# A change to a kernel

A Trainium2 kernel in raw Bass. Each change is traced through the code before it is run; then its result is given, and at the end why.

## The inputs

From the reference program:

~~~python
D_MODEL = 1024
BATCH = 1
SEQ = 256
DEPTH = 1
D_MIX = D_MODEL
GLA_HEADS = 4
GLA_DV = (D_MIX // 2) // GLA_HEADS
GLA_DK = GLA_DV // 2
GLA_LOWRANK = 16
GLA_TAU = 16.0
GLA_CHUNK = 16
ATT_HEADS = 8
ATT_HD = (D_MIX - GLA_HEADS * GLA_DV) // ATT_HEADS
DILATIONS = ((128, 1), (512, 4), (2048, 16))
ATT_BLOCK = 128
N_GROUPS = 4
EXPERTS_PER_GROUP = 8
N_EXPERTS = N_GROUPS * EXPERTS_PER_GROUP
TOP_K = 2
D_FF_EXPERT = 512
MOE_BLOCK = 128
EPS = 1e-6
GLA_QK = GLA_HEADS * GLA_DK
GLA_V = GLA_HEADS * GLA_DV
ATT_W = ATT_HEADS * ATT_HD
IN_SIZES = (GLA_QK, GLA_QK, GLA_V, GLA_V, GLA_LOWRANK, ATT_W, ATT_W, ATT_W)
IN_SPLITS = tuple(sum(IN_SIZES[:i + 1]) for i in range(len(IN_SIZES) - 1))
IN_COLS = sum(IN_SIZES)
CTX_LEN = 256
GRID_W = 64
CHUNK = 64
HG_DK = 128
HG_HEADS = D_MODEL // HG_DK
HG_DV = D_MODEL // HG_HEADS
HG_FDIM = HG_HEADS * HG_DK
HG_VDIM = HG_HEADS * HG_DV
ML_HEADS = 4
ML_DV = D_MODEL // ML_HEADS
ML_DK = ML_DV // 2
ML_QKDIM = ML_HEADS * ML_DK
def setup_inputs(seed=0):
    out = dict(first_inputs(seed))
    for name, value in second_inputs(seed + 1).items():
        if name != "x":
            out[name + "_2"] = value
    return out
def setup_inputs(seed=0):
    import zlib
    import numpy as np
    out = dict(_drawn_inputs(seed))
    spreads = {}
    factors = {'router_group_b': 6.566,
     'router_expert_b': 3.429,
     'ctx_2': 2.771,
     'b_ada_2': 2.693,
     'norm1_g_2': 8.0,
     'norm2_g_2': 11.787,
     'hg_lb_logits_2': 6.852,
     'hg_norm_g_2': 8.0,
     'ml_conv_b_2': 64.0,
     'ml_norm_g_2': 44.694,
     'b_group_2': 20.003,
     'b_router_2': 46.504,
     'final_norm_g_2': 7.995,
     'ml_conv_w_2': 6.702}
    for name, (base, spread) in spreads.items():
        noise = np.random.default_rng([zlib.crc32(name.encode()), seed]).standard_normal(out[name].shape)
        drawn = base * np.exp(spread * noise) if base else spread * noise
        out[name] = jnp.asarray(drawn.astype(out[name].dtype))
    for name, factor in factors.items():
        out[name] = (out[name] * factor).astype(out[name].dtype)
    return out
~~~

## The kernel

This version passes the check below. Parts that the changes do not touch are left out, as marked.

~~~python
from contextlib import ExitStack, contextmanager
import concourse.bass as bass
from concourse import mybir
ALU = mybir.AluOpType
ACT = mybir.ActivationFunctionType
AX_X = mybir.AxisListType.X
F32 = mybir.dt.float32
I32 = mybir.dt.int32
U8 = mybir.dt.uint8
P = 128
D = 1024
T = 256
TT = T // P
KD = D // P
EPS = 1e-6
BANK = 512
LEVELS = (1, 2, 4, 8, 16, 32, 64)
GH, GDK, GDV, GLR = 4, 64, 128, 16
AH, AHD = 8, 64
HH, HDK, HDV = 8, 128, 128
MH, MDK, MDV = 4, 128, 256
GRID_W = 64
CONV_W = 5
NE, NG, EPG = 32, 4, 8
FF = 512
KF = FF // P
SLOTS = 32
# ... lines 28 to 30 left out
        self.sem, self.n = sem, 0
# ... lines 32 to 41 left out
def phase(c, tag):
    nc, sems = c.nc, []
    with ExitStack() as st:
        def sb(name, shape, dt=F32):
            return st.enter_context(nc.sbuf_tensor(tag + name, shape, dt))
        def sem(name):
            if name in FRESH.get(tag, ()):
                return c.fresh[tag + name]
            sems.append(nc.alloc_semaphore(tag + name))
            return sems[-1]
# ... lines 52 to 58 left out
    c.ring = sb("weight_ring", [P, 6, KD * FF])
    c.h = sb("residual", [P, TT, D])
# ... lines 61 to 73 left out
    c.ps = stack.enter_context(nc.psum_tensor("ps", [P, 8, BANK], F32))
# ... lines 75 to 86 left out
    c.S = c.states[:, 0:2 * D].rearrange("p (d n) -> p d n", d=2)
# ... lines 88 to 119 left out
def piece(c, slot, n=FF, k=KD):
    return c.ring[:, slot, 0:k * n].rearrange("p (k n) -> p k n", k=k)
def load_one(c, sp, sems, u, which, W, e=None, third=None):
    e = bass.ds(u, 1) if e is None else e
    slot = 3 * u + which
    if which == 2:
        src = W[2][0, e].rearrange("o (p k) f -> p o (k f)", k=KF)
    else:
        src = W[which][0, e].rearrange("o (p k) f -> p o (k f)", k=KD)
    dst = c.ring[:, slot, :] if u < 2 else third[:, which, :]
    sp.dma_start(dst.rearrange("p (o n) -> p o n", o=1), src).then_inc(sems[slot], 16)
# ... lines 131 to 141 left out
def mixer1(c, t, mod):
    nc, ps, h = c.nc, c.ps, c.h
    with phase(c, "m1_") as (st, sb, sem):
# ... lines 145 to 147 left out
        nT = sb("nT", [P, KD, T])
        sq = sb("sq", [P, D])
        cols = sb("cols", [P, 3 * KD])
        gcol, mc = cols[:, 0:KD], cols[:, KD:].rearrange("p (r k) -> p k r", r=2)
        stat = sb("stat", [P, 2, 16])
# ... lines 153 to 172 left out
        cnt, add = (home[x].rearrange("p (t n) -> p t n", t=TT) for x in ("cnt", "add"))
# ... lines 174 to 202 left out
        dist, part = Mf[:, 0:T].bitcast(I32), Mf[:, T:2 * T].bitcast(I32)
# ... lines 204 to 207 left out
        s_zero, s_ident, s_iota, s_dist, s_AT0 = (sem(x) for x in ("half_made", "ident_made", "iota_made", "dist_made", "AT_zeroed"))
        s_sq, s_stat, s_rstd = sem("squares"), sem("stat"), sem("rstd")
# ... lines 210 to 567 left out
        def _(act):
# ... lines 569 to 589 left out
            def take(j):
# ... lines 591 to 597 left out
                elif kind == "N":
                    dst = {3: gr, 4: gv, 5: av}[x][:, i, :]
# ... lines 600 to 631 left out
            for g, (it, jt, half) in enumerate(PT_GROUPS):
                act.wait_ge(s_PT, g + 1)
                hs = slice(half * 4, half * 4 + 4)
                dst = PT1[:, hs, :] if jt else PT0[:, hs, it * P:(it + 1) * P]
# ... lines 636 to 660 left out
            for tt in range(TT):
                act.activation(cjunk, xc[:, tt, :].rearrange("p (x n) -> p x n", x=2), ACT.Square,
                               accum_out=hstat[:, 0, 4 + tt:5 + tt]).then_inc(s_csq, 1)
# ... lines 664 to 671 left out
            def squares(g):
                tile, half = divmod(g, 2)
                act.wait_ge(s_h, g + 1 + (g == 3))
                act.activation(hjunk[tile][:, half * 512:half * 512 + 512], h[:, tile, half * 512:half * 512 + 512], ACT.Square,
                               accum_out=hstat[:, 0, g:g + 1]).then_inc(s_hsq, 1)
# ... lines 677 to 847 left out
def context(c, t, sb, sem, nT, sq, wide, kw):
    ps = c.ps
# ... lines 850 to 875 left out
    half = c.ctx_w
# ... lines 877 to 880 left out
    V = big[:].rearrange("p (t d) -> p t d", t=TT)
# ... lines 882 to 886 left out
    XW = T + 2
# ... lines 888 to 906 left out
    s_xt, s_n, s_raw, s_g, s_mv, s_rows = (sem("ctx_" + a) for a in ("x_tr", "nT", "raw", "gates", "moved", "rows_in"))
# ... lines 908 to 911 left out
    def sp_half(sp, v):
        g, second = unit(v)
# ... lines 914 to 918 left out
    def sp_step(sp, i):
        for v in range(2, HALVES):
            if STEP[v - 2] + 2 == i:
                g, second = unit(v - 2)
# ... lines 923 to 938 left out
    def act_rows(act):
        act.wait_ge(s_gm, 2)
        for b in range(4):
            act.wait_ge(s_xt, b + 1)
            for k in (2 * b, 2 * b + 1):
                ins = act.activation(nT[:, k, :], ps[:, b, (k % 2) * T:(k % 2 + 1) * T], ACT.Identity,
                                     scale=mcol[:, 0, k:k + 1], bias=c.modc[:, 1, k:k + 1])
# ... lines 946 to 969 left out
    def pe_early(pe, i, last=False):
# ... lines 971 to 1012 left out
    def pe_main(pe, i):
# ... lines 1014 to 1018 left out
        g, second = unit(v)
# ... lines 1020 to 1055 left out
    def act_early(act, i, last=False):
# ... lines 1057 to 1066 left out
        for what, g, r in late if last else early[i]:
            a = units[g][1]
            if what == "hf_tr":
                act.wait_ge(s_fill[6 + r], nth[what, g, r, 6 + r])
                act.activation(kdT[r].rearrange("p x t n -> p (x t n)"), ps[:, 6 + r, :], ACT.Copy).then_inc(s_take[6 + r], 1)
            elif what == "C":
                for d in range(2):
                    act.wait_ge(s_fill[6 + d], nth[what, g, r, 6 + d])
                    act.activation(c.C[:, d, 2 * a + r, :], ps[:, 6 + d, 0:VW], ACT.Copy).then_inc(s_take[6 + d], 1)
            elif what == "states":
                d, h0 = a // 2, 4 * (a % 2) + 2 * r
                act.wait_ge(s_fill[6 + r], nth[what, g, r, 6 + r])
                act.activation(c.S[:, d, h0 * P:(h0 + 2) * P], ps[:, 6 + r, 0:2 * P], ACT.Copy).then_inc(s_take[6 + r], 1)
# ... lines 1080 to 1083 left out
    def act_main(act, i):
# ... lines 1085 to 1088 left out
        g, second = unit(at_step[i])
# ... lines 1090 to 1114 left out
        link = lambda ins: c.vch(dve, ins)
        link(dve.memset(Vm[:, :, :, MDV:VW], 1.0))
        dve.memset(Xc, 0.0).then_inc(s_pad, 1)
    def dve_step(dve, i):
        link = lambda ins: c.vch(dve, ins)
# ... lines 1120 to 1164 left out
        if i in at_step and unit(at_step[i])[1] and units[unit(at_step[i])[0]][0] in ("mk", "hf"):
# ... lines 1166 to 1169 left out
            if kind == "mk":
                for j in range(2):
                    ch = 2 * a + j
                    src, dst = Xc[:, j * XW:j * XW + T + 4], Kc[g][:, j, :]
# ... lines 1174 to 1204 left out
def moe(c, t, w, last):
    nc, ps, h = c.nc, c.ps, c.h
    with phase(c, w["tag"]) as (st, sb, sem):
# ... lines 1208 to 1215 left out
        if last:
            free = h[:].rearrange("p t d -> p (t d)")
            wide, frow = free[:, 0:D].rearrange("p (v n) -> p v n", v=8), free[:, D:2 * D]
            srow, wrow = (free[:, a:a + 2 * T].rearrange("p (a n) -> p a n", a=2) for a in (0, 2 * T))
            cmp = frow[0:1, 0:(MAXBLK - NE) * NE].rearrange("p (b e) -> p b e", e=NE)
            tri = c.mask_x[:].rearrange("p l n -> p (l n)").bitcast(F32)[:, 0:P]
            more = sb("fifth_down", [P, KD * FF])
        else:
            kw = h[:].rearrange("p t d -> p (t d)").rearrange("p (d t n) -> p d t n", d=2, t=TT)
            frow = c.ctx_w[:, 0, 0:D]
            wide, srow, wrow = sb("wide", [P, 8, P]), sb("srow", [P, 2, T]), sb("wrow", [P, 2, T])
            cmp = c.ctx_big[0:1, 0:(MAXBLK - NE) * NE].rearrange("p (b e) -> p b e", e=NE)
            tri = sb("tri", [P, P])
            more = sb("fourth_down", [P, KD * FF])
        route = sb("routing", [P, 2 * T])
        Gw2, GwT = route[:, 0:T], route[:, T:2 * T]
        pos_ps, pos0_ps, tot_ps = ps[:, 6, 0:2 * NE], ps[:, 6, 256:256 + TT], ps[:, 7, 256:256 + NE]
        by_expert = lambda a, b: route[:, a * NE:b * NE].rearrange("p (t e) -> p t e", e=NE)
        em, pos, etmp, both = by_expert(0, 2), by_expert(6, 8), by_expert(12, 14), by_expert(14, 16)
# ... lines 1235 to 1237 left out
        if SETS == 3:
            nT, sq = third[:, 1, 0:KD * T].rearrange("p (k n) -> p k n", k=KD), third[:, 0, 0:D]
        else:
            nT = sb("nT", [P, KD, T])
            sq = sb("sq", [P, D])
        stat = sb("stat", [P, 2, 4])
        part = sb("stat_part", [P, TT, 2])
        RW = 2 * NE
        gl, el = lg[:, 0, :, 0:NG], lg[:, 1]
        ie = sb("iota_e", [P, NE])
        ip_i = sb("iota_p_i", [P, 1], I32)
# ... lines 1249 to 1258 left out
        slot = sb("slot", [P, 2, TT])
# ... lines 1260 to 1264 left out
        base = sb("base", [P, NE])
# ... lines 1266 to 1269 left out
        sp_ = sb("slot_of_partition", [P, 1])
        Gt = sb("Gt", [P, TT, SLOTS])
        Gtmp = sb("Gtmp", [P, TT, SLOTS])
        xg = sb("xg", [P, KD, SLOTS])
        xT = sb("xT", [P, KD, SLOTS])
        act_g = sb("act_g", [P, P])
        g = sb("g", [P, KF, 32])
        gT = sb("gT", [P, KF, 32])
        y = sb("y", [P, 256])
        raw_T = None if last else c.ring[:, 4, 0:KD * (T + 1)].rearrange("p (k n) -> p k n", k=KD)
        x = context(c, t, sb, sem, nT, sq, wide, kw) if "context" in w else None
        s_frow, s_frt, s_fr, s_gm = sem("final_row_in"), sem("final_row_spread"), sem("final_row_ready"), sem("gate_in")
        s_first, s_uph, s_tot = [sem(f"first_half_in{j}") for j in range(2)], sem("half_up_done"), sem("totals_done")
        s_sq, s_stat, s_rstd, s_n = sem("squares"), sem("stat"), sem("rstd"), sem("normed")
        s_tr, s_nTa, s_nTd, s_lg, s_lgtk = sem("tr"), sem("nT_even"), sem("nT_odd"), sem("lg_done"), sem("lg_taken")
        s_gd, s_ge, s_vd, s_ve, s_iota, s_ie = (sem(x) for x in ("gdiff", "gexp", "vdiff", "vexp", "iota", "iota_experts"))
        s_hot, s_pos, s_slot, s_rows, s_rtk = (sem(x) for x in ("hot", "pos_done", "slots", "rows_done", "rows_taken"))
        s_hot0, s_pos0 = sem("first_hot"), sem("first_pos_done")
        s_table = sem("block_table")
        sems = w["sems"]
        s_w1, s_w3, s_w2 = sems[0:3 * SETS:3], sems[1:3 * SETS:3], sems[2:3 * SETS:3] + sems[3 * SETS:]
        s_half = [sem(f"second_half_in{j}") for j in range(4)]
        downs = [c.ring[:, 2, :], c.ring[:, 5, :]] + ([third[:, 2, :]] if SETS == 3 else []) + [c.states[:, 0:KD * FF]]
        downs.append(more[:])
        ROW_AT, ROW_IN = (5, 4) if last else (STATIC - 1, STATIC - 2)
        AGAIN = (0, 1, 3) if SETS == 2 else (2, 0, 1)
        down_at = lambda i: i if i < len(downs) else AGAIN[(i - len(downs)) % len(AGAIN)]
        DOWN_AFTER = {2: 4, 3: 5, 5: 6, 6: 7, 7: 8, 8: 9, 9: 10} if SETS == 2 else {}
        DOWN_AFTER.update(((i, i) for i in range(11, STATIC)) if SETS == 2 else
                          ((i, {3: 6, 5: 5}.get(i, i + 1)) for i in range(3, STATIC - 1) if i != 4))
# ... lines 1300 to 1302 left out
        s_up, s_gather, s_comb, s_xm, s_down = (sem(x) for x in (
            "up_done", "gather_done", "combine_done", "x_scaled", "down_done"))
        s_silu, s_xg, s_y = sem("silu_done"), sem("x_transposed"), sem("y_taken")
        s_g, s_gT, s_Gt, s_xT, s_Gw = (sem(x) for x in ("g_ready", "gT_ready", "Gt_ready", "xT_ready", "Gw_ready"))
# ... lines 1307 to 1313 stand in the diff
        acc = lambda tt, a, b: ps[:, a:b, tt * 256:(tt + 1) * 256]
        def count(eng):
# ... lines 1316 to 1319 left out
        def _(sp):
            def load_down(i):
                e = bass.ds(i, 1)
                sp.dma_start(downs[down_at(i)].rearrange("p (o n) -> p o n", o=1),
                             W[2][0, e].rearrange("o (p k) f -> p o (k f)", k=KF)).then_inc(s_w2[down_at(i)], 16)
            def load_expert(i):
                u, e, done = i % SETS, bass.ds(i, 1), i - SETS + 1
                if done == 1:
                    for half in range(2):
                        sp.wait_ge((s_uph, s_up)[half], 1)
                        cs = slice(half * KD * FF // 2, (half + 1) * KD * FF // 2)
                        for which in range(2):
                            sp.dma_start(c.ring[:, which, cs].rearrange("p (o n) -> p o n", o=1),
                                         W[which][0, e].rearrange("o (p k) f -> p o (k f)", k=KD)[:, :, cs]).then_inc((s_first, sems)[half][which], 16)
                else:
                    sp.wait_ge(s_up, done)
                    load_one(c, sp, sems, u, 0, W, e, third)
                    load_one(c, sp, sems, u, 1, W, e, third)
                if i in DOWN_AFTER:
                    later = DOWN_AFTER[i]
                    sp.wait_ge(s_down, max(j for j in range(later) if down_at(j) == down_at(later)) + 1)
                    load_down(later)
            if mod is not None:
# ... lines 1343 to 1347 left out
            for i in range(SETS, STATIC):
                load_expert(i)
                if x is not None:
                    x.sp_step(sp, i)
            def load_last(u, e, done):
                sp.wait_ge(s_up, done)
                for half in range(2):
                    cs = slice(half * KD * FF // 2, (half + 1) * KD * FF // 2)
                    for which in range(2):
                        sp.dma_start(c.ring[:, 3 * u + which, cs].rearrange("p (o n) -> p o n", o=1),
                                     W[which][0, e].rearrange("o (p k) f -> p o (k f)", k=KD)[:, :, cs]).then_inc((sems[3 * u + which], s_half[2 * u + which])[half], 16)
                sp.wait_ge(s_down, done)
                load_one(c, sp, sems, u, 2, W, e)
            pairs = count(sp)
            er = sp.alloc_register(w["tag"] + "expert")
            def expert_of(i):
                sp.load(er, eid_i[0:1, bass.ds(i, 1)])
                return bass.ds(sp.snap(er), 1)
            with sp.Fori(0, pairs) as q:
                for u in range(2):
                    load_last(u, expert_of(2 * q + (STATIC + u)), 2 * q + (STATIC + u - 1))
# ... lines 1369 to 1375 stand in the diff
                sp.wait_ge(s_up, 2 * pairs + STATIC)
                for p in (0, 1, 3):
                    m2_load(c, sp, t, p)
                sp.wait_ge(s_down, 2 * pairs + STATIC)
                m2_load(c, sp, t, 2)
# ... lines 1381 to 1398 stand in the diff
            pool.tensor_tensor(c.gain2[:, 0, :], c.gain2[:, 0, :], c.gain2[:, 1, :], ALU.mult).then_inc(s_rgain, 1)
            pool.wait_ge(s_sum, 2)
            link(pool.tensor_scalar(c.rowb[:, 0:TT], stat[:, 0, 0:TT], 1.0 / D, EPS, ALU.mult, ALU.add))
            link(pool.tensor_scalar(stat[:, 1, 2:4], c.rowb[:, 0:TT], EPS, None, ALU.mult))
            pool.wait_ge(s_out, 2)
            link(pool.tensor_scalar(stat[:, 0, 2:4], stat[:, 0, 2:4], 1.0 / D, None, ALU.mult))
            link(pool.tensor_tensor(stat[:, 1, 2:4], stat[:, 1, 2:4], stat[:, 0, 2:4], ALU.add))
            link(pool.tensor_tensor(c.hsq[:], stat[:, 1, 2:4], c.neg_half[:, 0:TT], ALU.pow))
        @block.tensor
        def _(pe):
            def residual(ms=range(4)):
                for m in ms:
                    mm = pe.matmul(ps[:, m, :].rearrange("p (t n) -> p t n", t=TT), c.ident[:], h[:, :, m * 256:(m + 1) * 256],
                              start=True, stop=False, skip_group_check=True)
                if ms[-1] == 3:
                    mm.then_inc(s_comb, 1)
            def first_positions():
                pe.wait_ge(s_hot0, 1)
                pe.wait_ge(s_iota, 1)
# ... lines 1418 to 1425 left out
            def gather():
                for tt in range(TT):
                    for j in range(4):
                        mm = pe.matmul(ps[32 * j:32 * j + 32, 5, 0:256], Gt[:, tt, :], n[:, tt, j * 256:(j + 1) * 256],
                                       start=(tt == 0), stop=(tt == TT - 1))
                mm.then_inc(s_gather, 1)
            def combine():
                for tt in range(TT):
                    for m in range(4):
                        r = slice(32 * m, 32 * m + 32)
                        mm = pe.matmul(ps[:, m, tt * 256:(tt + 1) * 256], GwT[r, tt * P:(tt + 1) * P], y[r, :],
                                       start=False, stop=False, skip_group_check=True)
                mm.then_inc(s_comb, 1)
# ... lines 1439 to 1450 stand in the diff
            if x is not None:
# ... lines 1452 to 1458 stand in the diff
                w13 = here[:, 0:2, :].rearrange("p w (k f) -> p w k f", k=KD)
                known = isinstance(i, int)
                down = down_at(i) if known else u
                w2 = downs[down].rearrange("p (k f) -> p k f", k=KF)
                pe.wait_ge(s_xT, i + 1)
                pe.wait_ge(s_g, i + 1)
                for k in range(KD):
                    if known and k == 0:
# ... lines 1467 to 1471 left out
                    elif looped and k == 0:
                        pe.wait_ge(s_w1[u], 16 * q + (16 * (LOOPED // SETS) + 16))
                        pe.wait_ge(s_w3[u], 16 * q + (16 * (LOOPED // SETS) + 16))
                    elif not known and not looped and k % 4 == 0:
                        if k == 0:
# ... lines 1477 to 1482 stand in the diff
                        mm = pe.matmul(ps[32 * j:32 * j + 32, 4, 0:256].rearrange("p (w f) -> p w f", w=2),
                                       xT[:, k, :], w13[:, :, k, j * P:(j + 1) * P],
                                       start=(k == 0), stop=(k == KD - 1))
                    if known and i == 0 and k == KD // 2 - 1:
                        mm.then_inc(s_uph, 1)
                    if known and i == 0 and k == 5:
# ... lines 1489 to 1508 stand in the diff
                        x.pe_main(pe, i)
                pe.wait_ge(s_gT, i + 1)
                pe.wait_ge(s_xg, i + 2)
                if looped:
                    pe.wait_ge(s_w2[down], 16 * q + 16 * down_nth(LOOPED + u))
                else:
                    pe.wait_ge(s_w2[down], 16 * down_nth(i) if known else 16 * q + (16 * down_uses(u) + 16))
                for j in range(KF):
                    for m in range(4):
                        mm = pe.matmul(ps[32 * m:32 * m + 32, 5, 0:256], gT[:, j, :],
                                       w2[:, j, m * 256:(m + 1) * 256], start=(j == 0), stop=(j == KF - 1))
                mm.then_inc(s_down, 1)
                if x is not None and second:
                    x.pe_taken(pe)
                    residual()
                    pe.wait_ge(s_Gw, 1)
                    combine()
# ... lines 1526 to 1529 left out
                if known and i == ROW_AT:
                    pe.wait_ge(s_rows, 1)
                    pe.wait_ge(s_rtk, 2)
                    if x is not None:
                        x.pe_ended(pe)
                    pe.wait_ge(s_frow, 16)
                    for half in range(2):
                        pe.matmul(ps[:, 6 + half, :], c.ones[0:1, :], frow[0:1, 512 * half:512 * half + 512], start=True, stop=True).then_inc(s_frt, 1)
# ... lines 1538 to 1547 left out
            pe.wait_ge(s_Gw, 2 * pairs + STATIC)
            pe.wait_ge(s_y, 2 * pairs + (STATIC + 1))
            combine()
            if not last:
                for m in range(4):
                    pe.wait_ge(s_end, m + 1)
# ... lines 1554 to 1567 left out
        def _(act):
            for tt in range(TT):
                act.activation(n[:, tt, :], h[:, tt, :], ACT.Copy, scale=c.hsq[:, tt:tt + 1]).then_inc(s_n, 1)
# ... lines 1571 to 1577 left out
            act.activation(act_g[:], c.ones[:], gated).then_inc(s_y, 1)
            def expert(i):
                known = isinstance(i, int)
                act.wait_ge(s_up, i + 1)
                act.wait_ge(s_g, i + 1)
                if mod is None or known and i == 0:
                    act.wait_ge(s_y, i + 1)
                act.activation(act_g[:], ps[:, 4, 0:P], gated).then_inc(s_silu, 1)
                if x is not None and known:
                    x.act_early(act, i)
                def take_y():
                    act.wait_ge(s_down, i + 1)
                    if not known or i:
                        act.wait_ge(s_comb, i + 1)
                    act.activation(y[:], ps[:, 5, 0:256], ACT.Copy).then_inc(s_y, 1)
                second = known and i == 1
# ... lines 1594 to 1598 left out
                if mod is None and not second:
                    take_y()
                if known and i == ROW_IN:
                    act.wait_ge(s_table, 1)
                    act.dma_start(frow[0:1, :], t[w["fg"]].rearrange("(o d) -> o d", o=1)).then_inc(s_frow, 16)
                if known and i == ROW_AT:
                    act.wait_ge(s_frt, 2)
                    for half in range(2):
                        act.activation(frow[:, 512 * half:512 * half + 512], ps[:, 6 + half, :], ACT.Copy).then_inc(s_fr, 1)
# ... lines 1608 to 1610 left out
            with act.Fori(0, pairs) as q:
                for u in range(2):
                    expert(2 * q + (STATIC + u))
# ... lines 1614 to 1620 stand in the diff
                    act.wait_ge(s_htr, m + 1)
                    for k in (2 * m, 2 * m + 1):
                        act.activation(raw_T[:, k, 0:T], ps[:, 4 + m, (k % 2) * T:(k % 2 + 1) * T], ACT.Copy,
                                       scale=c.gain2[:, 0, k:k + 1]).then_inc(s_raw, 1)
                for tt in range(TT):
                    act.activation(nT[:, 4 * tt:4 * tt + 4, :], acc(tt, 0, 4), ACT.Square, accum_out=stat[:, 0, tt:tt + 1]).then_inc(s_sum, 1)
        @block.vector
        def _(dve):
# ... lines 1629 to 1636 stand in the diff
                else:
                    dve.tensor_tensor(xT[:], xg[:], by_k(gain), ALU.mult).then_inc(s_xm, 1)
                    dve.wait_ge(s_xm, j + 1)
# ... lines 1640 to 1644 left out
            for tt in range(TT):
                dve.scalar_tensor_tensor(lg[:, :, tt, :], two(ps[:, 5, tt * RW:(tt + 1) * RW]), c.hsq[:, tt:tt + 1], two(c.rowb[:]),
                                         ALU.mult, ALU.add).then_inc((s_g, s_lgtk)[tt], 1)
            dve.wait_ge(s_lgtk, 1)
            dve.wait_ge(s_g, 1)
            wide_of = lambda x, m: x[:, :, None].to_broadcast([P, TT, m])
            row_of = lambda x, m: x[:, None, 0:m].to_broadcast([P, TT, m])
            def below(dst, vals, bound, m):
# ... lines 1653 to 1665 left out
            dve.tensor_tensor(hot0, hot0, slot[:, 1, :], ALU.mult).then_inc(s_hot0, 1)
# ... lines 1667 to 1673 left out
            ins.then_inc(s_Gt, 1)
# ... lines 1675 to 1683 left out
            dve.wait_ge(s_Gt, 1)
# ... lines 1685 to 1688 left out
            link(dve.tensor_reduce(topi[:], etmp[:], AX_X, ALU.min))
            dve.tensor_tensor(hot[:, 0], row_of(ies, NE), wide_of(topi, NE), ALU.is_equal)
            link(at_index(em, topi, pos))
# ... lines 1692 to 1698 stand in the diff
                    ins = dve.tensor_scalar(Gt[:, tt, :], ie[:], pos[:, tt, e:e + 1], both[:, tt, e:e + 1], ALU.is_equal, ALU.mult)
                ins.then_inc(s_Gt, 1)
            dve.wait_ge(s_pos, 1)
# ... lines 1702 to 1704 left out
            link(dve.tensor_scalar(nblk[:], tot_ps, float(SLOTS - 1), float(SLOTS), ALU.add, ALU.max))
            link(dve.tensor_copy(nblk_i[:], nblk[:]))
            link(dve.tensor_scalar(nblk_i[:], nblk_i[:], SLOTS.bit_length() - 1, None, ALU.logical_shift_right))
            link(dve.tensor_scalar(nblk[:], nblk_i[:], 1.0, None, ALU.subtract))
            def slots():
                link(dve.tensor_tensor_scan(cum[:], c.ones[:, 0:NE], nblk[:], 0.0, ALU.mult, ALU.add))
                link(dve.tensor_tensor(base[:], cum[:], nblk[:], ALU.subtract))
                link(dve.tensor_tensor(base[:], base[:], ie[:], ALU.subtract))
                link(dve.tensor_scalar(base[:], base[:], float(SLOTS), float(SLOTS * (NE - 1)), ALU.mult, ALU.add))
                link(dve.tensor_scalar(over[:], pos[:], float(SLOTS), None, ALU.is_ge))
                link(dve.tensor_tensor(over[:], over[:], row_of(base, NE), ALU.mult))
                dve.wait_ge(s_Gt, 3)
                link(dve.scalar_tensor_tensor(pos[:], row_of(ie, NE), float(SLOTS), pos[:], ALU.mult, ALU.add))
                link(dve.tensor_tensor(pos[:], pos[:], over[:], ALU.add))
            def gates():
# ... lines 1720 to 1729 left out
                if last:
                    dve.wait_ge(s_comb, 1)
# ... lines 1732 to 1738 left out
            def rows():
                dve.wait_ge(s_rows, 1)
                dve.tensor_copy(srow[:], ps[:, 6, :].rearrange("p (a n) -> p a n", a=2)).then_inc(s_rtk, 1)
                dve.tensor_copy(wrow[:], ps[:, 7, :].rearrange("p (a n) -> p a n", a=2)).then_inc(s_rtk, 1)
                dve.wait_ge(s_rtk, 2)
            def block_table():
                link(dve.tensor_tensor(cmp[:], ibx[0:1, :, None].to_broadcast([1, MAXBLK - NE, NE]),
                                       cum[0:1, None, :].to_broadcast([1, MAXBLK - NE, NE]), ALU.is_ge))
                link(dve.tensor_reduce(eid[:], cmp[:], AX_X, ALU.add))
                link(dve.tensor_scalar(eid_i[:, NE:], eid[:], float(NE - 1), None, ALU.min))
                link(dve.tensor_copy(eid_i[:, 0:NE], ie[0:1, :]))
                link(dve.tensor_scalar(npair[:], cum[0:1, NE - 1:NE], float(NE + 1 - STATIC), None, ALU.add))
# ... lines 1751 to 1753 left out
            def expert(i):
                known = isinstance(i, int)
                def step(j, ins):
                    ins.then_inc(s_vo, 1)
                    if known:
# ... lines 1759 to 1785 stand in the diff
                    slots()
                    gated_y()
                    gates()
# ... lines 1789 to 1802 stand in the diff
                    next_partition(0)
                    if x is not None:
                        x.dve_start(dve)
                dve.wait_ge(s_comb, i + 1)
# ... lines 1807 to 1814 stand in the diff
                if known and i == 4:
                    block_table()
                if not known or i > 1:
                    gated_y()
            for i in range(STATIC):
                expert(i)
            assert stepped[0] == STATIC * VO
# ... lines 1822 to 1828 left out
            dve.wait_ge(s_comb, 2 * pairs + (STATIC + 1))
            by_m = lambda ap: ap.rearrange("p (m n) -> p m n", m=4)
            if not last:
                dve.wait_ge(s_fr, 2)
                for m in range(4):
                    cs = slice(m * 256, m * 256 + 256)
                    dve.tensor_tensor(h[:, :, cs], ps[:, m, :].rearrange("p (t n) -> p t n", t=TT),
                                      frow[:, None, cs].to_broadcast([P, TT, 256]), ALU.mult).then_inc(s_end, 1)
                dve.wait_ge(s_end, 4)
                for tt in range(TT):
# ... lines 1839 to 1856 stand in the diff
M2_PIECES = [("w_in_2", a) for a in (O_HQ, O_HQ + 512, O_HF, O_HF + 512, O_HF + 1024, O_HF + 1536, O_HV, O_HV + 512, O_HG, O_HG + 512,
                                     O_MQ, O_MQ + 512, O_MV, O_MV + 512, O_MG, O_MG + 512, O_P11, O_P12, O_P11 + 512, O_P12 + 512)] + \
# ... lines 1859 to 1863 left out
M2_AT = {p: 4 * turn + slot for slot, ps in enumerate(M2_SLOTS) for turn, p in enumerate(ps)}
# ... lines 1865 to 1867 left out
def mixer2(c, t, mod):
    nc, ps, h = c.nc, c.ps, c.h
    with phase(c, "m2_") as (st, sb, sem):
# ... lines 1871 to 1875 left out
        S, C, mctx, lb, oml = c.S, c.C, c.mctx, c.lb, c.oml
        by_k = lambda v: v.rearrange("p (k n) -> p k n", k=KD)
        nT, nTp = by_k(c.three[:, 2, 0:KD * T]), by_k(c.three[:, 2, KD * T:])
# ... lines 1879 to 1893 left out
        V = Vb.rearrange("p (t d) -> p t d", t=TT)
# ... lines 1895 to 1898 left out
        X = FT[:, 0:8 * PADW].rearrange("p (a n) -> p a n", a=8)
        QK = FT[:, 2080:4128].rearrange("p (a n) -> p a n", a=8)
# ... lines 1901 to 1933 left out
        stat = sb("stat", [P, 2, 16])
# ... lines 1935 to 1939 left out
        tri = sb("tri", [P, 2, P])
# ... lines 1941 to 1954 left out
        s_ys, s_yr, s_silu, s_y, s_ytr, s_ya = (sem(a) for a in ("y_stat", "y_rstd", "hg_gate", "y_ready", "y_tr", "yaT"))
        s_pick = sem("ml_pick")
        s_pad, s_g, s_raw, s_mv, s_rows, s_az, s_ln, s_max, s_ex, s_cols, s_ctk = (sem("ml_" + a) for a in (
# ... lines 1958 to 2002 left out
        def _(sp):
            W = [t[x] for x in ("w_gate_2", "w_up_2", "w_down_2")]
# ... lines 2005 to 2019 left out
            sp.dma_start(c.states[:, 0:KD * FF].rearrange("p (o n) -> p o n", o=1),
                         W[2][0, bass.ds(3, 1)].rearrange("o (p k) f -> p o (k f)", k=KF)).then_inc(c.s_e2[9], 16)
# ... lines 2022 to 2027 left out
        def _(pool):
# ... lines 2029 to 2043 left out
            pool.affine_select(out=tri[:, 0, :], in_=tri[:, 0, :], compare_op=ALU.is_ge, fill=0.0, base=0,
                               pattern=[[1, P]], channel_multiplier=-1).then_inc(s_tri, 1)
            pool.affine_select(out=tri[:, 1, :], in_=tri[:, 1, :], compare_op=ALU.is_ge, fill=0.0, base=0,
                               pattern=[[-1, P]], channel_multiplier=1).then_inc(s_tri, 1)
            pool.wait_ge(s_nT, 8)
            pool.tensor_copy(nTp[:].rearrange("p k (q r) -> p k q r", r=ROWS),
                             nT[:].rearrange("p k (r q) -> p k q r", r=ROWS)).then_inc(s_nTp, 1)
# ... lines 2051 to 2055 left out
            pool.wait_ge(s_silu, 1)
# ... lines 2057 to 2061 left out
            pool.tensor_tensor(stat[:, 1, :], stat[:, 0, :], c.neg_half[:], ALU.pow).then_inc(s_yr, 1)
            pool.wait_ge(s_y, 2)
# ... lines 2064 to 2100 left out
            pool.tensor_tensor(stat[:, 1, 0:TT], stat[:, 0, 0:4:2], stat[:, 0, 1:4:2], ALU.add).then_inc(s_hrs, 1)
            pool.wait_ge(s_hrs, 1)
            pool.tensor_scalar(stat[:, 1, 0:TT], stat[:, 1, 0:TT], 1.0 / D, EPS, ALU.mult, ALU.add).then_inc(s_hrs, 1)
# ... lines 2104 to 2360 left out
        def _(act):
# ... lines 2362 to 2476 left out
            def squares(g):
                half, tile = divmod(g, 2)
                at = 2 * tile + half
                act.activation(junk[g], h[:, tile, half * 512:half * 512 + 512], ACT.Square,
                               accum_out=stat[:, 0, at:at + 1]).then_inc(s_hsq, 1)
# ... lines 2482 to 2494 left out
        def _(dve):
# ... lines 2496 to 2541 left out
            def first(d):
# ... lines 2543 to 2807 left out
def two_blocks(nc, t, mod):
    with ExitStack() as stack:
        c = setup(nc, stack)
        with ExitStack() as st:
# ... lines 2812 to 2819 left out
            c.three = st.enter_context(nc.sbuf_tensor("expert_set_2", [P, 3, KD * FF], F32))
# ... lines 2821 to 2844 left out
~~~

## The check

Each version is built for the chip and then run in the instruction-level simulator with its race detector on. The run must end, and the outputs must be finite and agree with the reference within bounds. A version can fail by a data race, a semaphore race, a deadlock, NaN or inf, wrong values, a read of memory that it has not written, or a refusal by the build. The simulator fills memory that was never written with NaN and refuses most reads of bytes that still belong to an earlier tile.

## Change 1, to the kernel above

~~~diff
--- before.py
+++ after.py
@@ -1307,7 +1307,9 @@
         s_vo = sem("vector_order")
         s_sum, s_end = sem("end_squares"), sem("end_rows")
         s_out = sem("out_done")
-        if not last:
+        if last:
+            s_gained, s_end1 = sem("row_applied"), sem("second_end_rows")
+        else:
             s_htr, s_raw, s_rgain = sem("h_transposed"), sem("raw_ready"), sem("raw_gain")
         VO = 5 if x is None else 6
         W = [t[w[x]] for x in ("w1", "w3", "w2")]
@@ -1369,7 +1371,7 @@
             if last:
                 o = t["out"].rearrange("b (t p) d -> p (b t) d", p=P)
                 for tt in range(TT):
-                    sp.wait_ge(s_end, tt + 1)
+                    sp.wait_ge((s_end, s_end1)[tt], 1)
                     sp.dma_start(o[:, tt, :], n[:, tt, :]).then_inc(s_out, 16)
                 sp.wait_ge(s_out, 16 * TT)
             else:
@@ -1381,18 +1383,19 @@
         @block.gpsimd
         def _(pool):
             link = lambda ins: c.pch(pool, ins)
+            link(pool.memset(tri[:], 1.0))
+            pool.affine_select(out=tri[:], in_=tri[:], compare_op=ALU.is_gt, fill=0.0, base=0,
+                               pattern=[[1, P]], channel_multiplier=-1).then_inc(s_iota, 1)
             pool.iota(ie[:], [[1, NE]], base=0, channel_multiplier=0, allow_small_or_imprecise_dtypes=True).then_inc(s_ie, 1)
             pool.wait_ge(s_ie, 1)
             pool.tensor_scalar(ies[:], ie[:], 1.0 / 1024, None, ALU.mult).then_inc(s_ie, 1)
             link(pool.iota(ibx[:], [[1, MAXBLK - NE]], base=0, channel_multiplier=0, allow_small_or_imprecise_dtypes=True))
-            link(pool.iota(ip_i[:], [[0, 1]], base=0, channel_multiplier=1))
-            link(pool.memset(tri[:], 1.0))
-            pool.affine_select(out=tri[:], in_=tri[:], compare_op=ALU.is_gt, fill=0.0, base=0,
-                               pattern=[[1, P]], channel_multiplier=-1).then_inc(s_iota, 1)
+            pool.iota(ip_i[:], [[0, 1]], base=0, channel_multiplier=1).then_inc(s_iota, 1)
             if x is not None:
                 x.pool_start(pool)
             if last:
-                pool.wait_ge(s_stat, 1)
+                pool.wait_ge(s_sum, 2)
+                link(pool.tensor_scalar(stat[:, 0, 0:TT], stat[:, 0, 0:TT], 1.0 / D, EPS, ALU.mult, ALU.add))
                 pool.tensor_tensor(stat[:, 1, 0:TT], stat[:, 0, 0:TT], c.neg_half[:, 0:TT], ALU.pow).then_inc(s_rstd, 1)
                 return
             link(pool.tensor_scalar(c.gain2[:, 1, :], c.modc[:, 0, KD:2 * KD], 1.0, None, ALU.add))
@@ -1439,12 +1442,12 @@
             if x is not None:
                 x.pe_transposes(pe, (0, 1))
             else:
-                residual((0, 1))
+                residual((0,))
             first_positions()
             if x is not None:
                 x.pe_transposes(pe, (2,))
             else:
-                residual((2,))
+                residual((1,))
             pe.wait_ge(s_n, 2)
             pe.wait_ge(s_Gt, 1)
             gather()
@@ -1452,7 +1455,7 @@
                 x.pe_transposes(pe, (3,))
                 keep_busy(c, pe, 7, 5)
             else:
-                residual((3,))
+                residual((2,))
                 keep_busy(c, pe, 7, 2)
             def expert(i, q, u, looped=False):
                 here = c.ring[:, 3 * u:3 * u + 3, :] if u < 2 else third[:]
@@ -1477,6 +1480,11 @@
                             pe.wait_ge(s_w1[u], 16 * q + (16 * TURNS + 16))
                             pe.wait_ge(s_w3[u], 16 * q + (16 * TURNS + 16))
                         else:
+                            pe.wait_ge(s_Gt, i + 2)
+                            pe.wait_ge(s_y, i + 1)
+                            gather()
+                            pe.wait_ge(s_Gw, i)
+                            combine()
                             pe.wait_ge(s_half[2 * u], 16 * q + 16)
                             pe.wait_ge(s_half[2 * u + 1], 16 * q + 16)
                     for j in range(4):
@@ -1489,20 +1497,23 @@
                         positions()
                 mm.then_inc(s_up, 1)
                 first, second = known and i == 0, known and i == 1
+                if x is None and first:
+                    residual((3,))
                 if x is not None and known and not first:
                     x.pe_early(pe, i)
                 if x is None and known and i == 2:
                     pe.wait_ge(s_Gw, 1)
                     combine()
-                pe.wait_ge(s_Gt, i + 2)
-                pe.wait_ge(s_y, i + 1)
-                gather()
+                if known or looped:
+                    pe.wait_ge(s_Gt, i + 2)
+                    pe.wait_ge(s_y, i + 1)
+                    gather()
                 if second:
                     pe.wait_ge(s_slot, 1)
                     for v in range(8):
                         mm = pe.transpose(ps[:, 6 + v // 4, (v % 4) * P:(v % 4 + 1) * P], wide[:, v, :], c.ident[:])
                     mm.then_inc(s_rows, 1)
-                if not first and not second:
+                if (known or looped) and not first and not second:
                     pe.wait_ge(s_Gw, i)
                     combine()
                     if x is not None and known:
@@ -1614,7 +1625,10 @@
             act.wait_ge(s_comb, 2 * pairs + (STATIC + 1))
             if last:
                 for tt in range(TT):
-                    act.activation(nT[:, 4 * tt:4 * tt + 3, :], acc(tt, 0, 3), ACT.Square, accum_out=part[:, tt, 0:1]).then_inc(s_sum, 1)
+                    act.activation(nT[:, 4 * tt:4 * tt + 4, :], acc(tt, 0, 4), ACT.Square, accum_out=stat[:, 0, tt:tt + 1]).then_inc(s_sum, 1)
+                act.wait_ge(s_rstd, 1)
+                act.wait_ge(s_gained, 2)
+                act.activation(n[:, 1, :], n[:, 1, :], ACT.Copy, scale=stat[:, 1, 1:2]).then_inc(s_end1, 1)
             else:
                 act.wait_ge(s_rgain, 1)
                 for m in range(4):
@@ -1629,8 +1643,12 @@
             link = lambda ins: c.vch(dve, ins)
             by_k = lambda v: v[:, 1, :, None].to_broadcast([P, KD, SLOTS])
             def take_x(j):
+                take_gathered(j)
+                scale_x(j)
+            def take_gathered(j):
                 dve.wait_ge(s_gather, j + 1)
                 dve.transpose(xg[:], ps[:, 5, 0:256].rearrange("p (s k) -> p k s", k=KD)).then_inc(s_xg, 1)
+            def scale_x(j):
                 dve.wait_ge(s_xg, j + 1)
                 if mod is None:
                     dve.tensor_tensor(xT[:], xg[:], by_k(gain), ALU.mult).then_inc(s_xT, 1)
@@ -1692,7 +1710,7 @@
             link(dve.tensor_reduce(gidx[:], em[:], AX_X, ALU.min))
             at_index(both, gidx, hot[:, 0]).then_inc(s_hot, 1)
             dve.tensor_tensor(hot[:, 1], row_of(ies, NE), wide_of(gidx, NE), ALU.is_equal)
-            dve.wait_ge(s_iota, 1)
+            dve.wait_ge(s_iota, 2)
             link(dve.tensor_scalar(ip_i[:], ip_i[:], SLOTS - 1, None, ALU.bitwise_and))
             def early_one_hot(e):
                 for tt in range(TT):
@@ -1759,27 +1777,52 @@
                         stepped[0] += 1
                     dve.wait_ge(s_vo, stepped[0] if known else i * VO + j)
                 def combine_weights(i):
-                    step(VO - 3, dve.scalar_tensor_tensor(GwT[:], srow[:, 0, :], sp_[:, 0:1], wrow[:, 0, :], ALU.is_equal, ALU.mult))
-                    step(VO - 2, dve.scalar_tensor_tensor(Gw2[:], srow[:, 1, :], sp_[:, 0:1], wrow[:, 1, :], ALU.is_equal, ALU.mult))
+                    step(VO - 3 if known else 2, dve.scalar_tensor_tensor(GwT[:], srow[:, 0, :], sp_[:, 0:1], wrow[:, 0, :], ALU.is_equal, ALU.mult))
+                    step(VO - 2 if known else 3, dve.scalar_tensor_tensor(Gw2[:], srow[:, 1, :], sp_[:, 0:1], wrow[:, 1, :], ALU.is_equal, ALU.mult))
                     dve.tensor_tensor(GwT[:], GwT[:], Gw2[:], ALU.add).then_inc(s_Gw, 1)
                 def next_partition(i):
                     dve.wait_ge(s_Gw, i + 1)
-                    step(VO, dve.tensor_scalar(sp_[:], sp_[:], float(SLOTS), None, ALU.add))
+                    step(VO if known else 5, dve.tensor_scalar(sp_[:], sp_[:], float(SLOTS), None, ALU.add))
                 def gated_y():
                     if mod is not None:
                         if known and i == 0:
                             dve.wait_ge(s_gm, 64)
                         dve.wait_ge(s_down, i + 1)
                         dve.tensor_tensor(y[:], ps[:, 5, 0:256], gate_m[:], ALU.mult).then_inc(s_y, 1)
-                dve.wait_ge(s_silu, i + 1)
-                if x is not None:
-                    step(1, dve.tensor_tensor(act_g[:], act_g[:], ps[:, 4, 0:P], ALU.mult))
-                spread = lambda v: v.rearrange("p (s k) -> p k s", k=KF)
-                dve.tensor_tensor(g[:], spread(act_g[:]), spread(ps[:, 4, P:2 * P]), ALU.mult).then_inc(s_g, 1)
-                dve.wait_ge(s_g, i + 2)
-                if not known or i:
-                    dve.wait_ge(s_down, i)
-                dve.transpose(gT[:], g[:]).then_inc(s_gT, 1)
+                def activations(first_step):
+                    dve.wait_ge(s_silu, i + 1)
+                    if x is not None:
+                        step(first_step, dve.tensor_tensor(act_g[:], act_g[:], ps[:, 4, 0:P], ALU.mult))
+                    spread = lambda v: v.rearrange("p (s k) -> p k s", k=KF)
+                    dve.tensor_tensor(g[:], spread(act_g[:]), spread(ps[:, 4, P:2 * P]), ALU.mult).then_inc(s_g, 1)
+                    dve.wait_ge(s_g, i + 2)
+                    if not known or i:
+                        dve.wait_ge(s_down, i)
+                    dve.transpose(gT[:], g[:]).then_inc(s_gT, 1)
+                def next_one_hot():
+                    dve.wait_ge(s_gather, i + 2)
+                    for tt in range(TT):
+                        ins = dve.tensor_scalar(Gtmp[:, tt, :], ie[:], slot[:, 0, tt:tt + 1], None, ALU.is_equal)
+                    step(VO - 4 if known else 1, ins)
+                    for tt in range(TT):
+                        ins = dve.scalar_tensor_tensor(Gt[:, tt, :], ie[:], slot[:, 1, tt:tt + 1], Gtmp[:, tt, :],
+                                                       ALU.is_equal, ALU.add)
+                    ins.then_inc(s_Gt, 1)
+                def next_slots():
+                    dve.wait_ge(s_Gt, i + 3)
+                    step(VO - 1 if known else 4, dve.tensor_scalar(slot[:], slot[:], -float(SLOTS), None, ALU.add))
+                if not known:
+                    take_gathered(i + 1)
+                    next_one_hot()
+                    dve.wait_ge(s_comb, i + 1)
+                    combine_weights(i)
+                    next_slots()
+                    next_partition(i)
+                    activations(VO)
+                    scale_x(i + 1)
+                    gated_y()
+                    return
+                activations(1)
                 take_x(i + 1)
                 if known and i == 0:
                     early_one_hot(2)
@@ -1789,14 +1832,7 @@
                     for two_or_one in (2.0, 1.0):
                         step(0, dve.tensor_scalar(slot[:], slot[:], -two_or_one * SLOTS, None, ALU.add))
                     return
-                dve.wait_ge(s_gather, i + 2)
-                for tt in range(TT):
-                    ins = dve.tensor_scalar(Gtmp[:, tt, :], ie[:], slot[:, 0, tt:tt + 1], None, ALU.is_equal)
-                step(VO - 4, ins)
-                for tt in range(TT):
-                    ins = dve.scalar_tensor_tensor(Gt[:, tt, :], ie[:], slot[:, 1, tt:tt + 1], Gtmp[:, tt, :],
-                                                   ALU.is_equal, ALU.add)
-                ins.then_inc(s_Gt, 1)
+                next_one_hot()
                 if known and i == 1:
                     rows()
                     combine_weights(0)
@@ -1807,8 +1843,7 @@
                 if known and i == 1:
                     gated_y()
                 combine_weights(i)
-                dve.wait_ge(s_Gt, i + 3)
-                step(VO - 1, dve.tensor_scalar(slot[:], slot[:], -float(SLOTS), None, ALU.add))
+                next_slots()
                 next_partition(i)
                 if x is not None and known:
                     x.dve_step(dve, i)
@@ -1839,18 +1874,12 @@
                     dve.tensor_tensor_reduce((sq[:], n[:, 1, :])[tt], h[:, tt, :], h[:, tt, :], 1.0, 0.0, ALU.mult, ALU.add,
                                              stat[:, 0, 2 + tt:3 + tt]).then_inc(s_out, 1)
                 return
-            for tt in range(TT):
-                hv = sq[:, 512 * tt:512 * tt + 256]
-                link(dve.tensor_copy(hv, ps[:, 3, tt * 256:(tt + 1) * 256]))
-                dve.tensor_tensor_reduce(sq[:, 512 * tt + 256:512 * tt + 512], hv, hv, 1.0, 0.0, ALU.mult, ALU.add, part[:, tt, 1:2]).then_inc(s_sum, 1)
-            dve.wait_ge(s_sum, 4)
-            link(dve.tensor_reduce(stat[:, 0, 0:TT], part[:], AX_X, ALU.add))
-            dve.tensor_scalar(stat[:, 0, 0:TT], stat[:, 0, 0:TT], 1.0 / D, EPS, ALU.mult, ALU.add).then_inc(s_stat, 1)
-            dve.wait_ge(s_rstd, 1)
             dve.wait_ge(s_fr, 2)
             for tt in range(TT):
-                dst = n[:, tt, :]
-                dve.scalar_tensor_tensor(by_m(dst), acc(tt, 0, 4), stat[:, 1, tt:tt + 1], by_m(frow[:]), ALU.mult, ALU.mult).then_inc(s_end, 1)
+                dve.tensor_tensor(by_m(n[:, tt, :]), acc(tt, 0, 4), by_m(frow[:]), ALU.mult).then_inc(s_gained, 1)
+            dve.wait_ge(s_rstd, 1)
+            dve.wait_ge(s_gained, 1)
+            dve.tensor_scalar(n[:, 0, :], n[:, 0, :], stat[:, 1, 0:1], None, ALU.mult).then_inc(s_end, 1)
 def m2_load(c, sp, t, p):
     name, a = M2_PIECES[p]
     load_cols(c, sp, c.s_m2, M2_AT[p] % 4, t[name], a)
~~~

### Trace

1. Hunks in order.
- Semaphores: `s_gained` and `s_end1` added when `last`.
- SP: tile 0 waits `s_end`, tile 1 waits `s_end1`, each for 1.
- Pool: `tri` is built first and increments `s_iota`. `ip_i` comes last and gives the second increment. The tail waits `s_sum` 2 and does the 1/D, EPS step on `stat`.
- PE start: residual groups 0, 1, 2 move one place later.
- PE expert: in the dynamic pairs, gather (bank 5) and combine (banks 0 to 3) move to k = 4 of the up matmuls (bank 4). `residual((3,))` follows expert 0's up. The old place is guarded by `known or looped`.
- ACT tail: squares over `acc(tt, 0, 4)` into `stat`, then scaling of `n[:, 1, :]`.
- DVE: `take_x` is split, the `ip_i` wait becomes 2, and the dynamic expert gets a new order.
- DVE tail: product of `acc` and `frow` into `n`, then scaling of `n[:, 0, :]`.

2. Pool start. Could PE read `tri` before it is complete? `affine_select` carries the first `s_iota` increment after the linked memset, and `first_positions` waits 1. Could DVE use `ip_i` early? Its increment is the second, and DVE waits 2 before the `bitwise_and`. `ibx` is issued with `link` ahead of `ip_i`. Both increments come from Pool, with a wait on `s_ie` and a link between them. The new pair of counts is sufficient.

3. Residual. Group 3 now runs after `mm.then_inc(s_up, 1)` of expert 0 and gives `s_comb` = 1. In the last block `wide`, `srow`, `wrow` and `frow` lie in `h`, which the residual reads. Can anything overwrite `h` first? DVE's expert 0 reaches `gates()` only after `take_x(1)`, which needs gather(0), issued after residual(3). `gates` also has `dve.wait_ge(s_comb, 1)`. `rows()` needs `s_rows` from expert 1, and the final-row DMA needs `s_table` from expert 4. Closed by the `s_comb` wait.

4. Dynamic pair on PE, expert i, with S for STATIC and first trip i = S. At k = 0 PE has waited `s_xT` S+1 and `s_g` S+1. At k = 4 it waits `s_Gt` S+2, given by expert S-1's one-hot (expert i brings the count to i+3). It waits `s_y` S+1, given after down(S-1). Gather then brings `s_gather` to S+2. `s_Gw` S comes from `combine_weights(S-1)`, and combine brings `s_comb` to S+1. A middle trip S+1 shifts every number by one. The last trip i = 2*pairs+S-1 leaves `s_comb` at 2*pairs+S, and the trailing combine gives the +1 that the tail waits for.
Does the gather's `start` damage the open up group? Up is in bank 4, gather in bank 5 and combine in banks 0 to 3. The Trainium skill's PSUM page limits a first matmul's clearing to its own bank and written quadrants, so bank 4 is untouched.

5. Dynamic order on DVE, same trip. `take_gathered(i+1)` waits `s_gather` i+2 and reads bank 5. `next_one_hot` overwrites `Gt` only after that gather. `s_comb` i+1 precedes the overwrite of `GwT`. `next_slots` waits `s_Gt` i+3 and `next_partition` waits `s_Gw` i+1.
Gather no longer implies that up(i) has finished with `xT`. Is `xT` overwritten early? `activations` waits `s_silu` i+1, which ACT gives after `s_up` i+1, and `scale_x(i + 1)` follows it. That closes the hazard.
Is there a cycle? None of the steps before `activations` needs up(i) complete; PE can finish up(i) without them beyond the values already listed. Down(i) waits `s_gT` i+1 and `s_xg` i+2, both produced ahead of `gated_y`. No cycle.

6. Step numbers. With VO = 5 the dynamic steps are 1, 2, 3, 4, 5. With VO = 6 `activations(VO)` adds step 6 after 1 to 5. `i * VO + j` therefore meets every count in order, and the static experts still make S*VO steps.
`y` in the gated block is written after `s_comb` i+1 and `s_down` i+1. In the other, ungated block `take_y` waits the same two. PE's next gather waits `s_y` i+2 before it rewrites bank 5. These close.

7. Tail semaphores in the last block. ACT's two squares give `s_sum` 2; Pool waits 2, links its in-place scaling and raises `s_rstd`. DVE's products give `s_gained` 1 and 2. DVE waits `s_rstd` 1 and `s_gained` 1 before scaling tile 0; ACT waits `s_rstd` and `s_gained` 2 before scaling tile 1. SP waits each tile's own semaphore. Pool does not touch PSUM. No count is mixed between engines and no cycle appears. Both `accum_out` columns are written before Pool reads them.
Shapes: `nT[:, 4 * tt:4 * tt + 4, :]` is 4 by 256, as is `acc(tt, 0, 4)`. `by_m` of `n` and `frow` is also 4 by 256. Each DVE product has one PSUM input.

8. Tail PSUM traffic. ACT passes `act.wait_ge(s_comb, 2 * pairs + (STATIC + 1))` and reads `acc(0, 0, 4)`, that is banks 0 to 3, columns 0 to 255, all partitions; then columns 256 to 511. DVE passes the same `s_comb` value and `dve.wait_ge(s_fr, 2)`, and reads the same banks in the new `tensor_tensor`. `s_fr` was raised in static expert ROW_AT, well before the tail, so it delays nothing here.
Does anything else order ACT against DVE? The removed lines held it: DVE read `acc(tt, 0, 4)` only after `dve.wait_ge(s_rstd, 1)`, which came through `s_stat` after `dve.wait_ge(s_sum, 4)`, so after both ACT squares. Before that wait DVE touched bank 3 only, while ACT kept to `acc(tt, 0, 3)`, banks 0 to 2. The new `s_rstd` wait stands below the two products, too late to order them. `s_gained` orders only the later ACT scaling.

9. Is a read beside a read harmless? The bytes are not changed, so it is no ordinary data hazard. The Trainium skill's PSUM page, however, counts two reads, one by ScalarE and one by VectorE, in the same bank and quadrant as a collision, with wrong data for the readers, even at disjoint columns. Both engines are released by the same PE increment and each streams 1024 elements over four banks in the same order, so overlap is essentially assured.
The non-last tail does order them: DVE's `s_end`, PE's wait on `s_end` m+1, and `s_htr` lead to ACT's squares. That path was not changed.

10. Weighing. Order, counts and lifetimes in the dynamic expert, residual and Pool hunks close. The one unordered pair is ACT's Square against DVE's product on banks 0 to 3 at the end of the last block. It is a bank conflict if the detector treats two reads in one bank as the hardware does; the values themselves would otherwise be right. With the protecting wait removed, the conflict is the likeliest first failure, with a pass as the close alternative.

Verdict before the run: it fails with a data race (chance of passing: 47 in 100).

### Result

The version failed with a data race.

~~~text
PsumBankConflict: PSUM bank conflict (core 0): DVE READ(ps) and the earlier Activation READ(ps) both use PSUM bank 0, partitions 0-31, and nothing orders them: the earlier instruction is Activation instruction #477 and engine DVE is only synchronized with Activation instructions through #475.
Prior Instruction I-10230 : ACT Activation out=[dt.float32@expert_set_2_set+5120:[[12288, 128], [1, 1024]], dt.float32@e2_stat_set+1:[[8, 128], [1, 1]]] in=[dt.float32@ps_set+256:[[4096, 128], [512, 4], [1, 256]], 0, 1, 0] func=ActivationFunctionType.Square  update:S[e2_end_squares]++1
Current Instruction I-11428 : DVE TensorTensor wait:S[e2_final_row_ready]>=2 out=[dt.float32@e2_n_set:[[2048, 128], [1, 1024]]] in=[dt.float32@ps_set:[[4096, 128], [512, 4], [1, 256]], dt.float32@residual_set+1024:[[2048, 128], [1, 1024]]] op=AluOpType.mult  update:S[e2_row_applied]++1
~~~

## Trying a fix

Steps 8 and 9 found this: ACT #477, the Square reading `ps` at +256 (`acc(1, 0, 4)`), is unordered with the DVE product of tile 0, while DVE is synchronized only through #475. Both squares must finish before either product, since all four accesses span banks 0 to 3.

~~~diff
--- before.py
+++ after.py
@@ -1876,4 +1876,5 @@
                 return
             dve.wait_ge(s_fr, 2)
+            dve.wait_ge(s_sum, 2)
             for tt in range(TT):
                 dve.tensor_tensor(by_m(n[:, tt, :]), acc(tt, 0, 4), by_m(frow[:]), ALU.mult).then_inc(s_gained, 1)
~~~

In the last block `s_sum` rises once per ACT square, so 2 means both have completed and DVE may read banks 0 to 3. ACT waits for `s_gained` only after issuing both squares, and Pool waits on the same final count, so no cycle arises. The products still need no `s_rstd`, as the change intended. The remaining risk is a later fault in the tail, in the reused `stat` columns or behind left-out lines; the counts recounted in the trace make it small. Chance of passing: 85 in 100.

The patched version passed the check.

The pass confirms that the added `dve.wait_ge(s_sum, 2)` clears the reported conflict and that no later check fails; the patched version was not run on a chip. The patch cures the fault and gives up only the overlap of DVE's products with ACT's squares. "Both squares must finish before either product" is too strong: ACT waiting `s_gained` 2 before its squares would also order them.

## Why change 1 failed

The deciding rule comes from the message and from the PSUM page of the Trainium skill: ScalarE and VectorE reads of one bank and quadrant collide, disjoint columns included, raise `PSUM_COLLISION`, and mostly return wrong data. Before the change, the bank 3 split, then `s_sum` 4 and `s_rstd`, kept the engines apart. A chip would be harmed where the streams overlap; this kernel on a chip: not run.

The trace in hindsight. The forecast was right, by the reported cause. Step 8 decided it: the full-width DVE read lost the `s_rstd` wait that had put it after both ACT squares, while `s_fr` orders nothing there.

Step 1 is false in one detail: residual group 0 keeps its place, and groups 1, 2 and 3 each move one place later; no later step rests on it. Recounted: `s_comb` S+1 after the first dynamic combine, `s_sum` 2 from the two ACT squares of the last block, and five or six steps per dynamic expert all hold.

The result settles the doubt in step 10: the detector does reject two reads in one bank. The patched version keeps every line of the change, so its pass supports the counts of steps 4, 6 and 7 in the simulator. Steps 4 and 5 leave out the `looped` experts: there PE still gathers after up(i), and how those trips are called rests on left-out lines. The non-last tail in step 9 rests partly on left-out PE lines, and "essentially assured" overlap is an estimate.

To carry over. When a change moves a PSUM read above a wait or widens it to more banks, check every other engine's access to the same bank and quadrant for an ordering wait, reads against reads and disjoint columns included.
